# A change to a kernel

A Trainium2 kernel in raw Bass. Each change is traced through the code before it is run; then its result is given, and at the end why.

## The inputs

From the reference program:

~~~python
D_MODEL = 1024
BATCH = 1
SEQ = 256
DEPTH = 2
CHUNK = 64
N_META = 16
N_PAD = CHUNK - N_META
N_MIXERS = 2
RMS_EPS = 1e-6
L2_EPS = 1e-6
GDN_QK_HEADS = 8
GDN_V_HEADS = 16
GDN_HEAD_DIM = 128
GDN_CONV = 4
GDN_KEY_DIM = GDN_QK_HEADS * GDN_HEAD_DIM
GDN_VAL_DIM = GDN_V_HEADS * GDN_HEAD_DIM
GDN_QKV_DIM = 2 * GDN_KEY_DIM + GDN_VAL_DIM
GDN_IN = GDN_QKV_DIM + GDN_VAL_DIM + 2 * GDN_V_HEADS
ML_HEADS = 4
ML_QK_DIM = 128
ML_V_DIM = 256
ML_GATE_CAP = 15.0
ML_QK_TOT = ML_HEADS * ML_QK_DIM
ML_V_TOT = ML_HEADS * ML_V_DIM
ML_IN = 2 * ML_QK_TOT + 2 * ML_V_TOT + 2 * ML_HEADS
FFN_DIM = 2816
FFN_CONV = 3
N_GDN_LAYERS = (DEPTH + 1) // 2
N_ML_LAYERS = DEPTH // 2
MEM_LEN = 256
POOL_GROUPS = 4
POOL_WINDOWS = (2, 4, 8, 16)
POOL_WIDTH = D_MODEL // 2
POOL_GC = POOL_WIDTH // POOL_GROUPS
N_HEADS = 8
HEAD_DIM = 64
ATTN_WIDTH = N_HEADS * HEAD_DIM
IDX_HEADS = 8
IDX_DIM = 64
TOPK_MAX = 256
Q_BLOCK = 128
ATTN_SCALE = HEAD_DIM ** -0.5
MEM_HEADS = 4
MEM_HEAD_DIM = 128
def setup_inputs(seed=0):
    out = dict(first_inputs(seed))
    for name, value in second_inputs(seed + 1).items():
        if name != "x":
            out[name + "_2"] = value
    return out
def setup_inputs(seed=0):
    import zlib
    import numpy as np
    out = dict(_drawn_inputs(seed))
    spreads = {}
    factors = {'ffn_conv_b': 3.852,
     'norm_g_2': 7.088,
     'pool_scale_2': 8.0,
     'mem_norm_g_2': 8.0,
     'rel_bias_2': 2.898}
    for name, (base, spread) in spreads.items():
        noise = np.random.default_rng([zlib.crc32(name.encode()), seed]).standard_normal(out[name].shape)
        drawn = base * np.exp(spread * noise) if base else spread * noise
        out[name] = __import__('jax').numpy.asarray(drawn.astype(out[name].dtype))
    for name, factor in factors.items():
        out[name] = (out[name] * factor).astype(out[name].dtype)
    return out
~~~

## The kernel

This version passes the check below. Parts that the changes do not touch are left out, as marked.

~~~python
from contextlib import ExitStack
import numpy as np
import concourse.bass as bass
from concourse import mybir
F32 = mybir.dt.float32
F32R = mybir.dt.float32r
ALU = mybir.AluOpType
ACT = mybir.ActivationFunctionType
AX = mybir.AxisListType.X
D = 1024
KD = 8
T = 272
# ... lines 13 to 29 left out
       ("one", 1), ("invc", 64)]
VOFF = {}
NV = 0
# ... lines 33 to 40 stand in the diff
    COFF[_n] = NC_
    NC_ += _c
BETA, G_, NG, EG, NEG_EG, EKT, EGL = range(7)
SHARED = [
    ("gdn_core_pe", "gtr gcs ss kt kT2p vtr gb kk ks qs tr kv av otr"),
# ... lines 46 to 52 stand in the diff
    ("ml_dve", "tgb lfn bb cc0 cc MM mrow fm2 WD vt hh pf hnd hT hL"),
    ("aside_pe", "rel mtr"),
    ("aside_act", "msq mss mH"),
# ... lines 56 to 58 left out
    ("end_pe", "xt sum fin"),
    ("end_act", "xs rxs fina"),
]
# ... lines 62 to 68 stand in the diff
    def fresh(self):
        self.dry, self.count = False, {}
    def sem(self, name):
# ... lines 72 to 74 left out
    def inc(self, *events, by=1):
        name = SEM.get(events[0][0], events[0][0])
        self.count[name] = self.count.get(name, 0) + by
        for e in events:
            self.value[e] = (name, self.count[name])
        return (events if self.dry else self.sem(name)), by
class Gate:
    def __init__(self, eng, events, dry):
        self.eng, self.events, self.dry, self.seen = eng, events, dry, {}
    def wait_ge(self, *event):
        if self.dry:
            self.eng.due.append(event)
            return
        name, v = self.events.value[event]
        if self.seen.get(name, 0) < v:
            self.seen[name] = v
            self.eng.wait_ge(self.events.sem(name), v)
class Clock:
    def __init__(self, fixed, each, when):
        self.at, self.fixed, self.each, self.when = 0.0, fixed, each, when
# ... lines 95 to 97 left out
    def spend(self, us, lag=0.0):
        self.open.append((self.due, us, lag, []))
        self.due = []
        return self
    def then_inc(self, events, by):
        self.open[-1][3].extend(events)
# ... lines 104 to 110 left out
        return len(self.open) < n
    def matmul(self, out, lhsT, rhs, start=True, stop=True):
        n, m = size(rhs), size(lhsT)
# ... lines 114 to 121 stand in the diff
            self.table = f
        return self.spend(0.19 + 0.84e-3 * size(out) + 1.3 * load + 0.19 * (accum_out is not None))
    def reciprocal(self, out, in_):
        return self.spend(0.14 + 6.3e-3 * size(out))
    def max(self, out, in_):
        return self.spend(0.15 + 1.04e-3 * size(in_))
# ... lines 128 to 159 left out
    def get(self, *key):
        if self.gate.dry:
            i = self.idle.pop(0)
            self.table[key] = i, self.free.get(i, [])
        i, free = self.table[key]
        for e in free:
            self.gate.wait_ge(*e)
        return i
    def put(self, i, *events):
        self.free[i] = list(events)
        self.idle.append(i)
def size(ap):
    n = 1
    for x in ap.shape[1:]:
        n *= x
    return n
def weave(flow, programs, clocks, start):
# ... lines 177 to 186 left out
    def spawn(*names):
        live.extend([n, pe.at] for n in names)
# ... lines 189 to 207 left out
    main = ("main",)
# ... lines 209 to 224 left out
def replay(flow):
    def run(tasks):
        gens = {}
        for name in flow:
            if name not in gens:
                gens[name] = tasks[name[0]](*name[1:])
            next(gens[name], None)
    return run
def build(nc, arr):
    plan = []
    with ExitStack() as ctx:
        ev = Events(ctx, nc)
        inc = ev.inc
        def sb(name, shape, dt=F32):
# ... lines 239 to 257 left out
        psum = [ctx.enter_context(nc.psum_tensor(f"ps{i}", [128, 512], F32)) for i in range(8)]
# ... lines 259 to 277 left out
        def C(name, a=0, n=None):
            o = COFF[name] + a
            return cst[:, o:o + (n if n is not None else dict(CST)[name] - a)]
# ... lines 281 to 283 left out
        ident, U, NM, ones = C("ident"), C("U"), C("NM"), C("ones")
# ... lines 285 to 287 left out
        def bcm(ap, n):
            p, a = ap.shape
            return ap.unsqueeze(1).broadcast_to([p, n, a])
        def four(ap, a=4):
            return ap.rearrange("p (a b) -> p a b", a=a)
# ... lines 293 to 299 stand in the diff
        qkT = [al(4, T) for _ in range(3)]
        vT = al(4, T)
# ... lines 302 to 308 left out
        ktoks = [al(3, 256) for _ in range(2)]
        kT2s = [al(2, T) for _ in range(2)]
# ... lines 311 to 316 stand in the diff
        first = [four(flat[:, 512 * n:512 * n + 512]) for n in range(4)]
        RB = [dict(zip(("vn", "vs", "oo", "rr"), first))] + \
             [{"rr": W[c]["E"], "vn": W[c]["T"], "vs": W[c]["Ca"], "oo": W[c]["Cb"], "tm": W[c]["Lt"]} for c in (1, 2)]
        oH, oL = al(16, T, r=True, at=16 * T), al(16, T, r=True, at=32 * T)
        def GS(c, n, P, h=0, m=16):
# ... lines 322 to 388 left out
        mHs.append(al(KD, N, r=True, at=m2))
        mLs.append(al(KD, N, r=True, at=m1))
# ... lines 391 to 400 left out
        def ps(*key):
            return psum[bank[key][0]]
# ... lines 403 to 419 left out
        def tensor(pe, run, dry):
            w = Gate(pe, ev, dry)
            done = set()
# ... lines 423 to 427 left out
            def spawn(*names):
                if dry:
                    dry[-1](*names)
            def room(banks, n):
                while dry and len(banks.idle) < n:
                    yield WAIT
# ... lines 434 to 449 left out
            def mm(out, lhsT, rhs, start=True, stop=True):
                return pe.matmul(out, lhsT, rhs, start=start, stop=stop)
# ... lines 452 to 563 left out
            def gates():
# ... lines 565 to 586 left out
            def vtr(g):
                for c, (o, P) in enumerate(TT):
# ... lines 589 to 595 left out
                    t.then_inc(*inc(("vtr", g, c)))
# ... lines 597 to 599 left out
            def core(g):
# ... lines 601 to 646 left out
                for c, (o, P) in enumerate(TT):
# ... lines 648 to 650 left out
                    for j in range(2):
                        mm(psum[b][0:P, j * P:(j + 1) * P], kT2[:, j, o:o + P], kT2[:, j, o:o + P])
                    for j in range(2):
                        t = mm(psum[b][0:P, (2 + j) * P:(3 + j) * P], kT2[:, j, o:o + P], Q[:, j, o:o + P])
                    t.then_inc(*inc(("kk", g, c)))
# ... lines 656 to 662 stand in the diff
                    yield from until("inv", g, c)
                    yield from until("vtr", g, c)
                    w_, B = W[c], RB[c]
                    if c == 0:
                        r = four(vtok[0:P, 0, :])
                    else:
# ... lines 669 to 681 left out
                        done.add(("vuse", g, c))
                        r = B["rr"][0:P]
                        yield 1.2
                        bg.put(bq, ("tm", g, c))
# ... lines 686 to 691 stand in the diff
                        w.wait_ge("rr", g, c)
                    for h in range(4):
                        t = mm(psum[b][0:P, h * 128:(h + 1) * 128], w_["Tt"][0:P, h, :], r[:, h, :])
                    t.then_inc(*inc(("tr", g, c)))
                    if c == 0:
                        done.add(("vuse", g, c))
# ... lines 698 to 714 left out
            def inv(g, c):
                o, P = TT[c]
                w_ = W[c]
# ... lines 718 to 720 left out
                w.wait_ge("C", g, c, 1)
# ... lines 722 to 728 left out
                while s < P:
                    Cx = w_["Cb"] if n % 2 == 0 else w_["Ca"]
                    yield from room(bg, 1)
                    b = bg.get("cm", g, c, s)
                    w.wait_ge("C", g, c, s)
                    w.wait_ge("T", g, c, s // 2)
                    for h in range(4):
                        t = mm(psum[b][0:P, h * P:(h + 1) * P], Cx[0:P, h, :], w_["T"][0:P, h, :])
                    t.then_inc(*inc(("cm", g, c, s)))
# ... lines 738 to 767 stand in the diff
                w_, B = W[c], RB[c]
                yield from room(bg, 1)
# ... lines 770 to 792 left out
            def gdn():
# ... lines 794 to 850 left out
            def rel():
# ... lines 852 to 860 left out
            def mls():
# ... lines 862 to 974 left out
            def index(l):
                for x, Wd in ((0, 128), (1, 256)):
                    for h in range(8):
                        yield from room(bg, 1)
                        b = bg.get("ix", l, x, h)
                        w.wait_ge("iqa", l, 3)
                        w.wait_ge("iqd", l, 2)
                        w.wait_ge("ik", l)
                        mm(psum[b][:, 0:Wd], half(iqT, h)[:, h // 2, x * 128:(x + 1) * 128],
                           half(ikT, h)[:, 0:Wd]).then_inc(*inc(("ix", l, x, h)))
                        bg.put(b, ("rl", l, x, h))
                        yield 0.8
                    for r in range(8):
                        yield 0.9
                    done.add(("madd", l, x))
# ... lines 990 to 1188 left out
            def last():
                for x in range(2):
                    b = bg.get("sum", x)
                    for k in range(KD):
                        w.wait_ge("sqp" if k % 4 == 3 else "sqa", "x1", k)
# ... lines 1194 to 1208 left out
            def main():
# ... lines 1210 to 1239 left out
                    bg2.idle, bg2.free = [6, 7], bg.free
                    bg.idle = [3, 4, 5]
                yield from second(0)
# ... lines 1243 to 1249 stand in the diff
            dums = [0]
            def split(q):
                u, raw, hi, _ = splits(q)
# ... lines 1253 to 1255 left out
                act.activation(hi, raw, ACT.Copy, bias=0.0, scale=1.0).then_inc(*inc(("hi", q)))
            feed = Feed(split)
            def a(out, in_, f, bias=0.0, scale=1.0, accum=None):
                return act.activation(out, in_, f, bias=bias, scale=scale, accum_out=accum)
# ... lines 1260 to 1269 left out
            def scale(i, k, hs, g, n):
                w.wait_ge("php" if k >= 6 else "ph", i, k // 2)
                a(mixT[:, k, 0:n], hs[:, k, :], ACT.Copy, scale=V("norm_w" if i != "xn0" else "ng2", g + k)).then_inc(*inc(("sca", i, k)))
            def highs(i, n, x=mixT):
                for j in range(4):
                    s = slice(2 * j, 2 * j + 2)
                    w.wait_ge("nm", i, j)
                    a(aH[:, s, 0:n], x[:, s, 0:n], ACT.Copy).then_inc(*inc(("nhi", i, j)))
# ... lines 1278 to 1300 left out
            def gates():
# ... lines 1302 to 1304 left out
                b = ps("gates")
                w.wait_ge("tile", "gates")
# ... lines 1307 to 1323 left out
            def vtr(g):
                for c, (o, P) in enumerate(TT):
                    if g:
                        w.wait_ge(*(("rr", g - 1, c) if c else ("tr", g - 1, 0)))
                    w.wait_ge("vtr", g, c)
                    a(vtok[0:P, c, :], ps("vtr", g, c)[0:P, :], ACT.Copy).then_inc(*inc(("vtok", g, c)))
                    yield
            def core(g):
# ... lines 1332 to 1348 left out
                for j in range(2):
                    w.wait_ge("kT2p", g, j)
                    a(kT2s[g % 2][:, j, :], ps("kT2", g, j)[:, 0:T], ACT.Copy).then_inc(*inc(("kT2", g, j)))
# ... lines 1352 to 1354 left out
                for c, (o, P) in enumerate(TT):
                    w.wait_ge("E", g, c)
                    a(W[c]["E"][0:P], W[c]["E"][0:P], ACT.Exp).then_inc(*inc(("Ee", g, c)))
                for _ in range(6 + 4 + 5 + 2):
                    yield
            def inv(g, c):
# ... lines 1361 to 1364 left out
                while s < P:
                    yield
                    w.wait_ge("cm", g, c, s)
                    w.wait_ge("At", g, c)
                    a(W[c]["E"][0:P], four(ps("cm", g, c, s)[0:P, 0:4 * P]), ACT.Copy).then_inc(*inc(("M", g, c, s)))
                    yield
# ... lines 1371 to 1376 stand in the diff
                yield
                w.wait_ge("oo", g, c)
# ... lines 1379 to 1390 left out
            def gdn():
                yield
                for ph, tiles in enumerate(GDN_TILES):
# ... lines 1394 to 1406 left out
                    for m, (kind, x) in enumerate(tiles):
                        for k in range(KD):
                            feed.take(128)
                            if k == KD - 1:
                                yield
                                flush()
                                if kind < 3:
# ... lines 1414 to 1416 left out
                                    if ph and m >= 4:
                                        w.wait_ge("vtr", ph - 1, 2)
                                    dst = qkT[ph % 3][:, m, :] if m < 4 else vT[:, m - 4, :]
                                    w.wait_ge("tile", f"gdn{ph}", m)
                                    a(dst, ps(f"gdn{ph}", m)[:, 0:T], ACT.Copy, scale=V("gconv", 4 * x + 3)).then_inc(*inc(("cv", ph, m)))
                                    if m % 4 == 3:
                                        late.append((kind, m))
                                else:
                                    gz = x // 4
                                    if x % 2:
                                        if gz == 2:
                                            w.wait_ge("vtr", 3, 2)
# ... lines 1429 to 1431 left out
                                        w.wait_ge("tile", f"gdn{ph}", m)
                                        a((vT if gz == 2 else szT)[:, x % 4, :], ps(f"gdn{ph}", m)[:, 0:T],
                                          ACT.Copy).then_inc(*inc(("zc", x)))
# ... lines 1435 to 1473 left out
            def mls():
# ... lines 1475 to 1566 left out
            def index(l):
                for x, Wd in ((0, 128), (1, 256)):
                    for h in range(8):
                        n = 8 * x + h
                        if n >= 2:
                            w.wait_ge("ia", l, (n - 2) // 8, (n - 2) % 8)
                        w.wait_ge("ix", l, x, h)
                        a(rl[h % 2][:, 0:Wd], ps("ix", l, x, h)[:, 0:Wd], ACT.Relu).then_inc(*inc(("rl", l, x, h)))
                        yield
                    for r in range(8):
                        yield
# ... lines 1578 to 1619 left out
            def second(l):
# ... lines 1621 to 1669 left out
                for br in range(3):
                    for m in range(KD):
# ... lines 1672 to 1681 left out
                        for k in range(4):
                            feed.take(128)
                            if k == 3 and br == 2:
                                w.wait_ge("pm", l, 2, m)
                                a(gH[:, m, :], sq[:, m, 0:N], ACT.Copy).then_inc(*inc(("gH", l, m)))
                            yield
                        ng += 1
                for m in range(KD):
                    for k in range(KD):
                        feed.take(128)
                        if k == KD - 1:
# ... lines 1693 to 1695 left out
                            if l == 0:
                                a(xg[:, m, :], xT[:, m, :], ACT.Copy, scale=V("ng2", 8 + m)).then_inc(*inc(("sca", "x0", m)))
                            else:
                                a(sq[:, m, 0:N], xT[:, m, :], ACT.Copy, scale=V("fg2", m)).then_inc(*inc(("xs", m)))
                        yield
            def last():
# ... lines 1702 to 1704 left out
                for k2 in range(2):
                    for x in range(2):
                        o_ = fin[:, x, k2 * 512:(k2 + 1) * 512]
                        if x:
                            w.wait_ge("rx", 1)
                            w.wait_ge("fin", 1, k2)
                            a(o_, ps("fin", 1, k2)[:, :], ACT.Copy, scale=rx[:, 3:4]).then_inc(*inc(("fina", k2)))
# ... lines 1712 to 1716 left out
            def main():
# ... lines 1718 to 1721 left out
                for k in range(KD):
# ... lines 1723 to 1725 left out
                    a(mixT[:, k, :], hsT[:, k, :], ACT.Copy, scale=V("norm_w", k)).then_inc(*inc(("sca", "in", k)))
# ... lines 1727 to 1737 left out
                add_norm("ml", "f1n", "mln", 48, N + 2, hsT[:, :, LATE:T])
                yield from ffn("f1", N + 2, 2, 1)
                yield from second(0)
                yield from second(1)
                last()
# ... lines 1743 to 1749 stand in the diff
            def split(q):
                u, raw, hi, lo = splits(q)
                if low_on(q) == "lo_dve":
                    w.wait_ge("hi", q)
                    dve.tensor_tensor(lo, raw, hi.bitcast(F32), ALU.subtract).then_inc(*inc(("lo_dve", q)))
            feed = Feed(split)
            def tt(out, x, y, op):
                return dve.tensor_tensor(out, x, y, op)
            def stt(out, x, s, y, op0, op1):
                return dve.scalar_tensor_tensor(out=out, in0=x, scalar=s, in1=y, op0=op0, op1=op1)
            def ts(out, x, s1, op0, s2=None, op1=None):
                if op1 is None:
                    return dve.tensor_scalar(out, x, s1, None, op0)
                return dve.tensor_scalar(out, x, s1, s2, op0, op1)
            def cp(out, x):
                return dve.tensor_copy(out, x)
            def root(i, n):
                w.wait_ge("ssq", i)
                dve.reciprocal(rsts[RST[i]][:, 0:n], ssr[:, 0:n]).then_inc(*inc(("rst", i)))
            def pair(x, j, n):
                return x[:, 2 * j:2 * j + 2, 0:n]
            def norm(i, n, x=mixT):
                root(i, n)
                r2 = bcm(rsts[RST[i]][:, 0:n], 2)
                def low(j):
                    w.wait_ge("nhi", i, j)
                    tt(pair(aL, j, n), pair(x, j, n), pair(aH, j, n).bitcast(F32), ALU.subtract).then_inc(*inc(("nlo", i, j)))
# ... lines 1777 to 1791 left out
                def add(j):
                    w.wait_ge("pmm", i, j)
                    tt(hs[:, 2 * j:2 * j + 2, :], hs[:, 2 * j:2 * j + 2, :], pair(mixT, j, n), ALU.add).then_inc(*inc(("ph", i, j)))
# ... lines 1795 to 1809 left out
            def gates():
# ... lines 1811 to 1842 left out
            def vtr(g):
                for c in range(3):
                    yield
            def core(g):
# ... lines 1847 to 1871 left out
                for c, (o, P) in enumerate(TT):
                    yield
                    w_ = W[c]
# ... lines 1875 to 1886 left out
                for c, (o, P) in enumerate(TT):
                    B = RB[c]
                    if c:
# ... lines 1890 to 1898 left out
                        tt(B["tm"][0:P], four(ps("qs", g, c)[0:P, :]), bc(GS(c, EG, P, hv, 4), 128), ALU.mult).then_inc(*inc(("tm", g, c)))
                    yield
                    w.wait_ge("tr", g, c)
                    tt(B["vn"][0:P], four(ps("tr", g, c)[0:P, :]), bc(GS(c, BETA, P, hv, 4), 128), ALU.mult).then_inc(*inc(("vn", g, c)))
# ... lines 1903 to 1911 left out
                    if c == 0:
                        cp(S[:, :, :], four(b[:, :])).then_inc(*inc(("S", g, 0)))
# ... lines 1914 to 1919 left out
            def inv(g, c):
                o, P = TT[c]
                w_ = W[c]
                w.wait_ge("C", g, c, 1)
                tt(w_["Tt"][0:P], bcm(ident[0:P, 0:P], 4), w_["Ca"][0:P], ALU.subtract).then_inc(*inc(("Tts", g, c, 1)))
                yield
                w.wait_ge("ct", g, c)
                tt(w_["T"][0:P], bcm(ident[0:P, 0:P], 4), four(ps("ct", g, c)[0:P, 0:4 * P]), ALU.subtract).then_inc(*inc(("T", g, c, 1)))
                yield
                s = 2
                while s < P:
# ... lines 1931 to 1933 left out
                    if 2 * s < P:
                        w.wait_ge(*(("x1", g, c, s) if P == 128 else ("x2", g, c, s)))
                        w.wait_ge("T", g, c, s // 2)
                        b = ps("x1", g, c, s)[0:P, 0:4 * P] if P == 128 else ps("x2", g, c, s)[0:P, 4 * P:8 * P]
                        tt(w_["T"][0:P], w_["T"][0:P], four(b), ALU.subtract).then_inc(*inc(("T", g, c, s)))
                    w.wait_ge("x2", g, c, s)
                    w.wait_ge("Tts", g, c, s // 2)
# ... lines 1941 to 1946 stand in the diff
                oo = B["oo"]
                rq4 = rqk[0:P, c, 0:2].unsqueeze(2).broadcast_to([P, 2, 2])
                f4 = lambda n: four(fac[0:P, c, 4 * n:4 * n + 4], 2)
                yield
                bv = four(ps("av", g, c)[0:P, :])
                w.wait_ge("av", g, c)
                if c == 0:
                    if g:
                        w.wait_ge("oT", g - 1, c)
                    cp(oo[0:P], bv).then_inc(*inc(("oo", g, c)))
# ... lines 1957 to 1974 left out
                if g == 3:
                    w.wait_ge("otr", g, c)
                    w.wait_ge("zs", 3)
# ... lines 1978 to 1983 stand in the diff
                    def flush():
                        for gz in late:
# ... lines 1986 to 1992 left out
                    for m, (kind, x) in enumerate(tiles):
                        for k in range(KD):
                            feed.take(128)
                            if k == KD - 1:
# ... lines 1997 to 2005 left out
                                else:
                                    gz = x // 4
                                    if x % 2 == 0:
                                        if gz == 2:
                                            w.wait_ge("vtr", 3, 2)
# ... lines 2011 to 2013 left out
                                        w.wait_ge("tile", f"gdn{ph}", m)
                                        cp((vT if gz == 2 else szT)[:, x % 4, :], b[:, 0:T]).then_inc(*inc(("zd", x)))
# ... lines 2016 to 2020 left out
                for g in range(3):
# ... lines 2022 to 2024 left out
                    tt(oL[:, x, :], oT[:, x, :], oH[:, x, :].bitcast(F32), ALU.subtract).then_inc(*inc(("oL", g)))
# ... lines 2026 to 2040 left out
            def rel():
# ... lines 2042 to 2045 left out
                    cp(rrep[:, h, :], ps("rel", h)[:, 0:511]).then_inc(*inc(("rrep", h)))
                    if h < 7:
                        yield
            def mls():
# ... lines 2050 to 2169 left out
            def index(l):
                for x, Wd in ((0, 128), (1, 256)):
                    a_ = acc[:, 0:Wd]
                    if x:
                        w.wait_ge("madd", l, 0)
                    cp(a_, C("adm", 0, 128) if x == 0 else C("adm", 128, 256)).then_inc(*inc(("ai", l, x)))
                    w.wait_ge("iw", l)
                    for h in range(8):
                        w.wait_ge("rl", l, x, h)
                        w.wait_ge(*(("ia", l, x, h - 1) if h else ("ai", l, x)))
                        stt(a_, rl[h % 2][:, 0:Wd], iw[:, x, h:h + 1], a_, ALU.mult, ALU.add).then_inc(*inc(("ia", l, x, h)))
                        yield
                    for r in range(8):
                        w.wait_ge(*(("ir", l, x, 2 * r - 1) if r else ("ia", l, x, 7)))
                        dve.max(mx8, a_).then_inc(*inc(("ir", l, x, 2 * r)))
                        w.wait_ge("ir", l, x, 2 * r)
                        dve.match_replace(a_, mx8, a_, MARK).then_inc(*inc(("ir", l, x, 2 * r + 1)))
                        yield
                    w.wait_ge("ir", l, x, 15)
                    ts(madd[x], a_, MARK, ALU.not_equal, s2=NEG, op1=ALU.mult).then_inc(*inc(("madd", l, x)))
# ... lines 2190 to 2257 left out
            def second(l):
# ... lines 2259 to 2310 left out
                for g in range(4):
# ... lines 2312 to 2316 left out
                    tt(yL[0][:, g, :], zz[:, g, :], yH[0][:, g, :].bitcast(F32), ALU.subtract).then_inc(*inc(("y0", l, g)))
                    yield
                ng = 0
                for br in range(3):
                    for m in range(KD):
# ... lines 2322 to 2324 left out
                        for k in range(4):
                            feed.take(128)
                            if k == 3:
# ... lines 2328 to 2336 left out
                                if br == 2:
                                    w.wait_ge("gH", l, m)
                                    tt(gL[:, m, :], sq[:, m, 0:N], gH[:, m, :].bitcast(F32), ALU.subtract).then_inc(*inc(("gL", l, m)))
# ... lines 2340 to 2348 left out
            def last():
# ... lines 2350 to 2353 left out
                for k2 in range(2):
                    w.wait_ge("fin", 0, k2)
                    ts(fin[:, 0, k2 * 512:(k2 + 1) * 512], ps("fin", 0, k2)[:, :], rx[:, 2:3], ALU.mult).then_inc(*inc(("find", k2)))
            def main():
                for k in range(KD):
                    w.wait_ge("xt", k)
                    cp(hsT[:, k, :], ps("xt", k)[:, 0:T]).then_inc(*inc(("hs0", k)))
# ... lines 2361 to 2366 left out
                add_norm("gdn", "f0n", T, hsT)
                yield from ffn("f0", T, 0)
                add_norm("f0", "mln", T, hsT)
                yield from mlstm()
                add_norm("ml", "f1n", N + 2, hsT[:, :, LATE:T])
                yield from ffn("f1", N + 2, 1)
# ... lines 2373 to 2379 stand in the diff
            def split(q):
                u, raw, hi, lo = splits(q)
                if low_on(q) == "lo_pool":
                    w.wait_ge("hi", q)
                    pool.tensor_tensor(lo, raw, hi.bitcast(F32), ALU.subtract).then_inc(*inc(("lo_pool", q)))
            feed = Feed(split)
            def tt(out, x, y, op):
                return pool.tensor_tensor(out, x, y, op)
            def pair(x, j, n):
                return x[:, 2 * j:2 * j + 2, 0:n]
            def norm(i, n, x=mixT):
                for j in (1, 3):
                    w.wait_ge("nhi", i, j)
                    tt(pair(aL, j, n), pair(x, j, n), pair(aH, j, n).bitcast(F32), ALU.subtract).then_inc(*inc(("nlop", i, j)))
            def residual(mix, i, n, hs, weight, g):
                w.wait_ge("rst", mix)
                w.wait_ge("mxs", mix, 7)
                tt(pair(mixT, 3, n), pair(mixT, 3, n), bcm(rsts[RST[mix]][:, 0:n], 2), ALU.mult).then_inc(*inc(("pmp", i)))
# ... lines 2398 to 2410 left out
            def gates():
# ... lines 2412 to 2415 left out
            def steps(n):
                return lambda *a: iter([None] * n)
            def inv(g, c):
                o, P = TT[c]
                w_ = W[c]
                def mask(dst, s):
                    tt(w_[dst][0:P], w_["Lt"][0:P], lmask(s, P), ALU.mult).then_inc(*inc(("C", g, c, s)))
                w.wait_ge("Lt", g, c)
# ... lines 2424 to 2428 left out
                while s < P:
                    if 2 * s < P:
                        if s == 2:
                            w.wait_ge("ct", g, c)
                            w.wait_ge("Tts", g, c, 1)
                        else:
                            w.wait_ge("cm", g, c, s // 2)
                        mask("Ca" if n % 2 == 0 else "Cb", 2 * s)
                    for _ in range(4):
# ... lines 2438 to 2443 stand in the diff
                    late = []
                    def flush():
                        for gz in late:
# ... lines 2447 to 2465 left out
                tt(oL[:, 12:16, :], oT[:, 12:16, :], oH[:, 12:16, :].bitcast(F32), ALU.subtract).then_inc(*inc(("oLp", 3)))
            def ffn(name, n, drop):
                def later(m):
# ... lines 2469 to 2472 left out
                    if m >= 2 and m % 2 == 0 or m == 2 * NF - 1:
                        j = (m - 1) // 2
                        w.wait_ge("fH", name, j)
                        tt(fL[:, j, 0:n], ct[(2 * j + 1) % 6][:, 0:n], fH[:, j, 0:n].bitcast(F32), ALU.subtract).then_inc(*inc(("fLp", name, j)))
# ... lines 2477 to 2486 left out
            def rel():
# ... lines 2488 to 2493 left out
            def mem():
                w.wait_ge("php", "f1n", 3)
# ... lines 2496 to 2516 left out
            def second(l):
# ... lines 2518 to 2568 left out
                if l == 0:
                    w.wait_ge("gL", l, 7)
                    pool.dma_start(sq[:, :, 0:N], mscr).then_inc(*inc(("ml",), by=16))
                for m in range(KD):
                    for k in range(KD):
                        feed.take(128)
                        if k == KD - 1:
# ... lines 2576 to 2578 left out
                            if l == 0 and m in (1, 3, 5):
                                w.wait_ge("sqa", "x0", m if m != 3 else 2)
                                if m == 3:
                                    w.wait_ge("sqp", "x0", 3)
                                tt(mixT[:, m - 1, 0:N], mixT[:, m - 1, 0:N], mixT[:, m, 0:N], ALU.add).then_inc(*inc(("sqm", "x0", m - 1)))
# ... lines 2584 to 2592 left out
            def main():
# ... lines 2594 to 2606 left out
                residual("f0", "mln", T, hsT, "norm_w", 32)
                norm("mln", T)
                yield from mlstm()
                residual("ml", "f1n", N + 2, hsT[:, :, LATE:T], "norm_w", 48)
                norm("f1n", N + 2)
# ... lines 2612 to 2618 stand in the diff
            w = Gate(sp, ev, dry)
            sp.dma_start(xt[0:16, 0, :], arr["meta_tokens"]).then_inc(*inc(("xl", 0), by=16))
            for c in (1, 2):
# ... lines 2622 to 2631 left out
        when, start, programs = {}, [0], []
# ... lines 2633 to 2657 left out
def constants():
    c = np.zeros((128, NC_), np.float32)
    p = np.arange(128)[:, None]
    j = np.arange(128)[None, :]
    def put(name, a, off=0):
        c[:a.shape[0], COFF[name] + off:COFF[name] + off + a.shape[1]] = a
    put("ident", (p == j) * 1.0)
    put("U", (p <= j) * 1.0)
# ... lines 2666 to 2672 stand in the diff
    put("adm", np.where(s < ((p + 128) // 64 + 1) * 64, 0.0, NEG), 128)
    return c
def buckets():
    rel = np.arange(511) - 255
    n = np.abs(rel)
# ... lines 2678 to 2683 left out
    def put(name, x):
        v[:x.shape[0], VOFF[name]:VOFF[name] + x.shape[1]] = x
# ... lines 2686 to 2739 left out
~~~

## The check

Each version is built for the chip and then run in the instruction-level simulator with its race detector on. The run must end, and the outputs must be finite and agree with the reference within bounds. A version can fail by a data race, a semaphore race, a deadlock, NaN or inf, wrong values, a read of memory that it has not written, or a refusal by the build. The simulator fills memory that was never written with NaN and refuses most reads of bytes that still belong to an earlier tile. The race detector takes semaphore waits and drains, with what follows from them, as order. Queue order serves between TensorE's matmuls and transposes, except in the row-tile case below; on another engine it does not order a compute instruction's write after an earlier compute instruction's read, whatever the distance. It also counts as data races, when nothing orders them, two engines on one PSUM bank and 32-partition quadrant, reads included; two matmuls from different row tiles of one tiling mode into one bank and quadrant; and two Pool instructions in which different Q7 cores both read or both write the same 16 partitions, the cores being counted from each operand's start partition. A wait on an engine's compute instruction covers its earlier compute instructions. Most reads of SBUF or PSUM bytes last written under another tensor's name are refused, padding included.

## Change 1, to the kernel above

~~~diff
--- before.py
+++ after.py
@@ -33,8 +33,8 @@
 for _n, _c in VEC:
     VOFF[_n] = NV
     NV += _c
-LV = [1, 2, 4, 8, 16, 32, 64]
-CST = [("ident", 128), ("ones", 128), ("U", 128), ("NM", T), ("lm", 128 * len(LV)), ("adm", 384)]
+LV = [1, 2, 4, 8, 16]
+CST = [("ident", 128), ("ones", 128), ("U", 128), ("NM", T), ("lm", 32 * len(LV)), ("id32", 32), ("adm", 384)]
 COFF = {}
 NC_ = 0
 for _n, _c in CST:
@@ -46,7 +46,9 @@
     ("gdn_core_act", "ga1 ga2 gac geg gs3 tsq rqs kT2 vtok Ee of of2 oT"),
     ("gdn_core_dve", "gd1 gd2 gdx gng gek gs1 gs2 rq ktok E At Lt S vn vs rr tm oo of0 of1 of3 of4 on oT3"),
     ("inverse_pe", "ct cm x1 x2"),
-    ("inverse_dve", "T Tts"),
+    ("inverse_act", "M La T64 Td"),
+    ("inverse_dve", "T Tts Ld"),
+    ("inverse_pool", "C"),
     ("ffn_act", "fi fs fH"),
     ("ml_pe", "cct mb mqk mvt pr hb"),
     ("ml_act", "lia lfa lfe lfl mtok me pa pq hn hH"),
@@ -62,7 +64,7 @@
 SEM = {kind: name for name, kinds in SHARED for kind in kinds.split()}
 TABLES = (ACT.Exp, ACT.Ln, ACT.Sqrt, ACT.Silu, ACT.Sigmoid, ACT.Tanh)
 WAIT = "wait"
-RST = {n: (i + 1) % 2 for i, n in enumerate(("in","gdn","f0n","f0","mln","ml","f1n","f1","xn0","x0"))}
+RST = {n: (i + 1) % 2 for i, n in enumerate(("in", "gdn", "f0n", "f0", "mln", "ml", "f1n", "f1", "xn0", "x0"))}
 class Events:
     def __init__(self, ctx, nc):
         self.ctx, self.nc, self.dry, self.sems, self.count, self.value = ctx, nc, True, {}, {}, {}
@@ -114,8 +116,8 @@
         if rhs.dtype == F32R:
             return self.spend(max(0.107, n * 0.4625e-3))
         return self.spend(2 * max(0.025, m / 1.2e3, 2 * n / 2.4e3))
-    def transpose(self, out, in_, ident):
-        return self.spend(max(0.025, in_.shape[0] / 1.2e3))
+    def transpose(self, out, in_, ident=None):
+        return self.spend(max(0.025, in_.shape[0] / 1.2e3) if ident is not None else 0.1 + 1.04e-3 * size(in_))
     def activation(self, out, in_, f, bias=0.0, scale=1.0, accum_out=None):
         load = f in TABLES and f != self.table
         if load:
@@ -293,7 +295,9 @@
         def half(ap, h):
             return ap[64 * (h % 2):64 * (h % 2) + 64]
         def lmask(s, P):
-            return bcm(C("lm", 128 * LV.index(s), 128)[0:P, 0:P], 4)
+            return bcm(C("lm", 32 * LV.index(s), 32)[0:P, 0:min(P, 32)], 4)
+        def quad(ap, q, n=1):
+            return ap[32 * q:32 * (q + n)]
         xt = al(3, D)
         top[0] = 0
         oT = al(16, T)
@@ -311,6 +315,15 @@
         vtok = al(3, 512)
         rqks = [al(3, 4) for _ in range(2)]
         W = [{n: al(4, P) for n in ("E", "Lt", "At", "T", "Tt", "Ca", "Cb")} for o, P in TT]
+        TR = []
+        for w_ in W:
+            t_, ca, cb = (w_[n][:, :, :].rearrange("p a b -> p (a b)") for n in ("T", "Ca", "Cb"))
+            if t_.shape[1] == 512:
+                C_ = {s: four(x) for s, x in zip(LV, [ca[:, 128 * n:128 * n + 128] for n in range(4)] + [cb[:, 0:128]])}
+                TR.append({"T": four(t_[:, 0:128]), "Tt": four(t_[:, 128:256]), "T64": four(t_[:, 256:512]), "C": C_,
+                           "L": four(cb[:, 128:256]), "M": four(cb[:, 256:384]), "M64": four(cb[:, 256:512])})
+            else:
+                TR.append(None)
         S = four(sq[:, :, :].rearrange("p a b -> p (a b)")[:, 1088:1600])
         flat = mixT[:, :, :].rearrange("p a b -> p (a b)")
         fac = four(flat[:, 2048:2096], 3)
@@ -656,7 +669,7 @@
                     yield 0.5
                     bg.put(b, ("At", g, c))
                     yield 0.3
-                spawn(("inv", g, 0), ("inv", g, 1), ("inv", g, 2))
+                spawn(("inv", g, 0), ("tri", g, 1), ("tri", g, 2))
                 if g:
                     yield from until("rec", g - 1)
                 for c, (o, P) in enumerate(TT):
@@ -686,6 +699,8 @@
                     yield from room(bg, 1)
                     b = bg.get("tr", g, c)
                     w.wait_ge("Tts", g, c, P // 2)
+                    if c:
+                        w.wait_ge("Td", g, c)
                     if c == 0:
                         w.wait_ge("vtok", g, 0)
                     else:
@@ -738,30 +753,86 @@
                     yield 0.2
                     bg.put(b, ("M", g, c, s))
                     yield 0.9
-                    last = 2 * s >= P
-                    yield from room(bg, 1 if last or P < 128 else 2)
-                    b2 = bg.get("x2", g, c, s)
-                    out, b = psum[b2][:, 4 * P:8 * P] if P < 128 else None, None
+                    yield from room(bg, 1)
+                    b = bg.get("x2", g, c, s)
                     w.wait_ge("M", g, c, s)
                     w.wait_ge("Tts", g, c, s // 2)
-                    if not last:
-                        if P == 128:
-                            b = bg.get("x1", g, c, s)
-                            out = psum[b]
+                    if 2 * s < P:
                         for h in range(4):
-                            t = mm(out[0:P, h * P:(h + 1) * P], w_["Tt"][0:P, h, :], w_["E"][0:P, h, :])
-                        if b is not None:
-                            t.then_inc(*inc(("x1", g, c, s)))
+                            mm(psum[b][0:P, (4 + h) * P:(5 + h) * P], w_["Tt"][0:P, h, :], w_["E"][0:P, h, :])
                     for h in range(4):
-                        t = mm(psum[b2][0:P, h * P:(h + 1) * P], w_["E"][0:P, h, :], w_["Tt"][0:P, h, :])
+                        t = mm(psum[b][0:P, h * P:(h + 1) * P], w_["E"][0:P, h, :], w_["Tt"][0:P, h, :])
                     t.then_inc(*inc(("x2", g, c, s)))
                     yield 0.2
-                    if b is not None:
-                        bg.put(b, ("T", g, c, s))
-                    bg.put(b2, ("Tts", g, c, s))
+                    bg.put(b, ("Tts", g, c, s))
                     yield 1.2
                     s *= 2
                     n += 1
+                done.add(("inv", g, c))
+            def tri(g, c):
+                R, Lt, Tt = TR[c], W[c]["Lt"], W[c]["Tt"]
+                yield 1.4
+                for s in LV[1:]:
+                    yield from room(bg, 1)
+                    b = bg.get("cm", g, c, s)
+                    w.wait_ge("C", g, c, s)
+                    w.wait_ge("T", g, c, s // 2)
+                    for h in range(4):
+                        for q in range(4):
+                            t = mm(quad(psum[b], q)[:, h * 32:h * 32 + 32], quad(R["C"][s], q)[:, h, :], quad(R["T"], q)[:, h, :])
+                    t.then_inc(*inc(("cm", g, c, s)))
+                    bg.put(b, ("M", g, c, s))
+                    yield 0.9
+                    yield from room(bg, 1)
+                    b = bg.get("x1", g, c, s)
+                    w.wait_ge("M", g, c, s)
+                    w.wait_ge("Tts", g, c, s // 2)
+                    for h in range(4):
+                        for q in range(4):
+                            t = mm(quad(psum[b], q)[:, h * 32:h * 32 + 32], quad(R["Tt"], q)[:, h, :], quad(R["M"], q)[:, h, :])
+                    t.then_inc(*inc(("x1", g, c, s)))
+                    bg.put(b, ("T", g, c, s))
+                    yield 0.9
+                yield from room(bg, 1)
+                b = bg.get("cm", g, c, 32)
+                w.wait_ge("T", g, c, 16)
+                for h in range(4):
+                    for q in (0, 2):
+                        t = mm(quad(psum[b], q + 1)[:, h * 32:h * 32 + 32], quad(Lt, q)[:, h, 32 * q + 32:32 * q + 64],
+                               quad(R["T"], q)[:, h, :])
+                t.then_inc(*inc(("cm", g, c, 32)))
+                bg.put(b, ("M", g, c, 32))
+                yield 0.9
+                yield from room(bg, 1)
+                b = bg.get("x2", g, c, 32)
+                w.wait_ge("M", g, c, 32)
+                w.wait_ge("Tts", g, c, 16)
+                for h in range(4):
+                    for q in (1, 3):
+                        mm(quad(psum[b], q - 1)[:, h * 32:h * 32 + 32], quad(R["M"], q)[:, h, :], quad(R["Tt"], q)[:, h, :])
+                for h in range(4):
+                    t = mm(quad(psum[b], 1)[:, 128 + h * 32:160 + h * 32], quad(R["Tt"], 1)[:, h, :], quad(R["M"], 1)[:, h, :])
+                t.then_inc(*inc(("x2", g, c, 32)))
+                bg.put(b, ("T", g, c, 32))
+                yield 0.9
+                yield from room(bg, 1)
+                b = bg.get("cm", g, c, 64)
+                w.wait_ge("T", g, c, 32)
+                w.wait_ge("T64", g, c)
+                w.wait_ge("Td", g, c)
+                for h in range(4):
+                    t = mm(psum[b][64:128, h * 64:h * 64 + 64], Lt[0:64, h, 64:128], R["T64"][0:64, h, :])
+                t.then_inc(*inc(("cm", g, c, 64)))
+                bg.put(b, ("M", g, c, 64))
+                yield 0.9
+                yield from room(bg, 1)
+                b = bg.get("x2", g, c, 64)
+                w.wait_ge("M", g, c, 64)
+                for h in range(4):
+                    t = mm(psum[b][0:64, h * 64:h * 64 + 64], R["M64"][64:128, h, :], Tt[64:128, h, 64:128])
+                t.then_inc(*inc(("x2", g, c, 64)))
+                bg.put(b, ("Tts", g, c, 64))
+                yield 0.6
                 done.add(("inv", g, c))
             def out(g, c):
                 o, P = TT[c]
@@ -1243,7 +1314,7 @@
                 yield from second(1)
                 last()
                 assert feed.u + 1 == NUNIT and feed.col == UNIT, (feed.u, feed.col)
-            run({"main": main, "gates": gates, "core": core, "vtr": vtr, "inv": inv, "out": out, "rel": rel, "mls": mls,
+            run({"main": main, "gates": gates, "core": core, "vtr": vtr, "inv": inv, "tri": tri, "out": out, "rel": rel, "mls": mls,
                  "mem": mem, "index": index, "heads": heads, "mheads": mheads, "att": att, "matt": matt, "regain": regain})
         def scalar(act, run, dry):
             w = Gate(act, ev, dry)
@@ -1371,6 +1442,36 @@
                     yield
                     yield
                     s *= 2
+            def tri(g, c):
+                R, Lt, Tt = TR[c], W[c]["Lt"], W[c]["Tt"]
+                w.wait_ge("Lt", g, c)
+                for q in range(2):
+                    t = a(quad(R["L"], q), quad(Lt, q)[:, :, 32 * q:32 * q + 32], ACT.Copy)
+                t.then_inc(*inc(("La", g, c)))
+                yield
+                for s in LV[1:]:
+                    w.wait_ge("cm", g, c, s)
+                    a(R["M"], four(ps("cm", g, c, s)[:, 0:128]), ACT.Copy).then_inc(*inc(("M", g, c, s)))
+                    yield
+                    yield
+                w.wait_ge("cm", g, c, 32)
+                for q in (1, 3):
+                    t = a(quad(R["M"], q), four(quad(ps("cm", g, c, 32), q)[:, 0:128]), ACT.Copy)
+                t.then_inc(*inc(("M", g, c, 32)))
+                w.wait_ge("T", g, c, 16)
+                for q in range(2):
+                    t = a(quad(R["T64"], q)[:, :, 32 * q:32 * q + 32], quad(R["T"], q), ACT.Copy)
+                t.then_inc(*inc(("T64", g, c)))
+                w.wait_ge("Tts", g, c, 16)
+                for q in range(4):
+                    t = a(quad(Tt, q)[:, :, 32 * q:32 * q + 32], quad(R["Tt"], q), ACT.Copy)
+                t.then_inc(*inc(("Td", g, c)))
+                yield
+                yield
+                w.wait_ge("cm", g, c, 64)
+                a(R["M64"][64:128], four(ps("cm", g, c, 64)[64:128, 0:256]), ACT.Copy).then_inc(*inc(("M", g, c, 64)))
+                yield
+                yield
             def out(g, c):
                 o, P = TT[c]
                 B = RB[c]
@@ -1743,7 +1844,7 @@
             def rel():
                 for _ in range(9):
                     yield
-            run({"main": main, "gates": gates, "core": core, "vtr": vtr, "inv": inv, "out": out, "rel": rel, "mls": mls,
+            run({"main": main, "gates": gates, "core": core, "vtr": vtr, "inv": inv, "tri": tri, "out": out, "rel": rel, "mls": mls,
                  "mem": mem, "index": index, "heads": heads, "mheads": mheads, "att": att, "matt": matt, "regain": regain})
         def vector(dve, run, dry):
             w = Gate(dve, ev, dry)
@@ -1941,6 +2042,40 @@
                     tt(w_["Tt"][0:P], w_["Tt"][0:P], four(ps("x2", g, c, s)[0:P, 0:4 * P]), ALU.subtract).then_inc(*inc(("Tts", g, c, s)))
                     yield
                     s *= 2
+            def tri(g, c):
+                R, Lt, Tt = TR[c], W[c]["Lt"], W[c]["Tt"]
+                w.wait_ge("Lt", g, c)
+                for q in (2, 3):
+                    t = cp(quad(R["L"], q), quad(Lt, q)[:, :, 32 * q:32 * q + 32])
+                t.then_inc(*inc(("Ld", g, c)))
+                dve.memset(R["T64"][0:32, :, 32:64], 0.0)
+                w.wait_ge("C", g, c, 1)
+                tt(R["Tt"], bcm(C("id32"), 4), R["C"][1], ALU.subtract).then_inc(*inc(("Tts", g, c, 1)))
+                w.wait_ge("Tts", g, c, 1)
+                dve.transpose(R["T"].rearrange("p a b -> p (a b)"), R["Tt"].rearrange("p a b -> p (a b)")).then_inc(*inc(("T", g, c, 1)))
+                yield
+                for s in LV[1:]:
+                    yield
+                    w.wait_ge("x1", g, c, s)
+                    w.wait_ge("T", g, c, s // 2)
+                    tt(R["T"], R["T"], four(ps("x1", g, c, s)[:, 0:128]), ALU.subtract).then_inc(*inc(("T", g, c, s)))
+                    w.wait_ge("T", g, c, s)
+                    w.wait_ge("Tts", g, c, s // 2)
+                    dve.transpose(R["Tt"].rearrange("p a b -> p (a b)"), R["T"].rearrange("p a b -> p (a b)")).then_inc(*inc(("Tts", g, c, s)))
+                    yield
+                yield
+                w.wait_ge("x2", g, c, 32)
+                b = ps("x2", g, c, 32)
+                w.wait_ge("T64", g, c)
+                ts(quad(R["T64"], 1)[:, :, 0:32], four(quad(b, 1)[:, 128:256]), -1.0, ALU.mult)
+                for q in (0, 2):
+                    t = ts(quad(Tt, q)[:, :, 32 * q + 32:32 * q + 64], four(quad(b, q)[:, 0:128]), -1.0, ALU.mult)
+                t.then_inc(*inc(("T", g, c, 32)))
+                yield
+                yield
+                w.wait_ge("x2", g, c, 64)
+                ts(Tt[0:64, :, 64:128], four(ps("x2", g, c, 64)[0:64, 0:256]), -1.0, ALU.mult).then_inc(*inc(("Tts", g, c, 64)))
+                yield
             def out(g, c):
                 o, P = TT[c]
                 B, rqk = RB[c], rqks[g % 2]
@@ -1978,6 +2113,9 @@
                     stt(oT[:, 12:16, o:o + P], four(ps("otr", g, c)[:, 0:4 * P]), V("gnw", 0), szT[:, :, o:o + P], ALU.mult,
                         ALU.mult).then_inc(*inc(("oT3", g, c)))
             def gdn():
+                for c in (1, 2):
+                    for q in range(1, 4):
+                        dve.memset(quad(W[c]["Tt"], q)[:, :, 0:32 * q], 0.0)
                 yield
                 for ph, tiles in enumerate(GDN_TILES):
                     late = []
@@ -2373,7 +2511,7 @@
                 yield from second(0)
                 yield from second(1)
                 last()
-            run({"main": main, "gates": gates, "core": core, "vtr": vtr, "inv": inv, "out": out, "rel": rel, "mls": mls,
+            run({"main": main, "gates": gates, "core": core, "vtr": vtr, "inv": inv, "tri": tri, "out": out, "rel": rel, "mls": mls,
                  "mem": mem, "index": index, "heads": heads, "mheads": mheads, "att": att, "matt": matt, "regain": regain})
         def gpsimd(pool, run, dry):
             w = Gate(pool, ev, dry)
@@ -2438,6 +2576,18 @@
                         yield
                     s *= 2
                     n += 1
+            def tri(g, c):
+                R = TR[c]
+                w.wait_ge("La", g, c)
+                w.wait_ge("Ld", g, c)
+                for s in LV:
+                    tt(R["C"][s], R["L"], lmask(s, 128), ALU.mult).then_inc(*inc(("C", g, c, s)))
+                yield
+                for s in LV[1:]:
+                    yield
+                    yield
+                for _ in range(4):
+                    yield
             def gdn():
                 yield
                 for ph, tiles in enumerate(GDN_TILES):
@@ -2612,7 +2762,7 @@
                 yield from ffn("f1", N + 2, 2)
                 yield from second(0)
                 yield from second(1)
-            run({"main": main, "gates": gates, "core": steps(22), "vtr": steps(3), "inv": inv, "out": steps(6), "rel": rel,
+            run({"main": main, "gates": gates, "core": steps(22), "vtr": steps(3), "inv": inv, "tri": tri, "out": steps(6), "rel": rel,
                  "mls": steps(200), "mem": mem, "index": steps(40), "heads": heads, "mheads": steps(20), "att": steps(2),
                  "matt": steps(2), "regain": steps(9)})
         def sync(sp, dry):
@@ -2666,7 +2816,8 @@
     put("NM", np.where(np.arange(T)[None, :] >= p, 0.0, NEG))
     for n, s in enumerate(LV):
         m = (p // (2 * s) == j // (2 * s)) & ((p // s) % 2 == 0) & ((j // s) % 2 == 1)
-        put("lm", m * 1.0, n * 128)
+        put("lm", m.reshape(4, 32, 4, 32)[np.arange(4), :, np.arange(4)].reshape(128, 32) * 1.0, n * 32)
+    put("id32", (p % 32 == np.arange(32)[None, :]) * 1.0)
     put("ones", np.ones((128, 128)))
     put("adm", np.where(j < (p // 64 + 1) * 64, 0.0, NEG))
     s = np.arange(256)[None, :]
~~~

### Trace

1. Hunks, in order.
 - `LV` shrinks to five sizes, and `CST` gets a packed `lm` (32 columns per size) and `id32`.
 - `SHARED` gains `inverse_act` ("M La T64 Td") and `inverse_pool` ("C"), and `Ld` joins `inverse_dve`. `RST` changes spacing only. `Clock.transpose` takes an optional identity.
 - `lmask` slices 32 columns, and `quad` is new. `TR` makes views inside `W[c]["T"]`, `["Ca"]` and `["Cb"]`.
 - Core spawns `tri` for c=1,2, and `tr` waits on `Td`.
 - PE `inv` loses its P=128 branch.
 - `tri` is added on PE, Act, DVE and Pool.
 - DVE `gdn` zeroes part of `Tt`. `constants` packs the masks.

2. Mask constants. `m.reshape(4,32,4,32)[arange(4), :, arange(4)]` has advanced indices split by a slice, so it gives (4,32,32), the four diagonal blocks, and then (128,32). For c=0 with P=16, `lmask` takes `[0:16, 0:16]` of block 0, the same values as before. That loop uses sizes 1, 2, 4, 8, all in `LV`. `put("id32", ...)` fills 128×32. `C` takes its offsets from `COFF`, so they follow.

3. `TR` layout for P=128, in 512 columns. T holds T 0:128, Tt 128:256 and T64 256:512. Ca holds C[1], C[2], C[4], C[8]. Cb holds C[16] 0:128, L 128:256, M 256:384 and M64 256:512. M and M64 overlap. Can M64 be written while PE still reads M? The M64 write waits on `cm 64`, which PE issues after `x2 32`, the last reader of M. A wait on an engine's compute instruction covers its earlier compute instructions, so that closes.

4. Row tiles and banks. In the trips s=2..16, row tile q writes `quad(psum[b], q)`, one row tile per quadrant. `cm 32`: rows 0 and 2 write quadrants 1 and 3. `x2 32`: row 1 writes quadrants 0 and 1, row 3 writes quadrant 2. `cm 64`: rows 0:64 write 64:128, and `x2 64` the reverse. No quadrant of one bank gets two row tiles within a step. Each bank goes back with its reader's event: `M` for cm, `T` for x1 and `x2 32`, `Tts` for `x2 64`. The next `get` waits on it. The Trainium skill allows tile starts at 0/32/64/96 and ties them to the operands' partitions; the operands match.

5. Start flags. Every matmul keeps `start=True`. The Trainium skill says that clears written-bits without clearing data; no output here accumulates, so the earlier columns of the bank survive.

6. Algebra. `Tts 1` is id32 − C[1]. The DVE transpose works on independent 32×32 blocks, and four heads of 32 columns by four quadrants is exactly that grid, so T is its transpose. Trip s: M = CᵀT, x1 = TtᵀM = TM, T −= TM, then Tt = Tᵀ. At 32, the L block (q+1,q) times T_q lands in quadrant q+1, then MᵀTt_q goes to quadrants 0 and 2, negated into Tt columns 32:64 and 96:128. `mm(Tt_1, M_1)` gives T64's lower-left. At 64: L21·T11, then M64ᵀ·Tt[64:128, 64:128], negated into Tt[0:64, 64:128]. The unmasked off-diagonal blocks of `Lt` are those the old masks kept whole.

7. Is every byte of `Tt` written before `tr`? Quadrant q has columns 0:32q zeroed in `gdn` and the diagonal from `Td`. Quadrants 0 and 2 get 32:64 and 96:128, and rows 0:64 get 64:128. That covers all 128 columns. `RB` does not alias `Tt`, so the zeros last over groups. `tr` waits on `Tts 64`, which covers the memsets, and on `Td`.

8. T64: quadrant 0 columns 32:64 come from the memset, both diagonals from Act, quadrant 1 columns 0:32 from DVE. `cm 64` waits on `T 32`, `T64` and `Td`. L gets quadrants 0,1 from Act and 2,3 from DVE, and Pool waits on both `La` and `Ld`.

9. DVE hazards inside `tri`. Writing T at s=4 follows the s=2 transpose that read T: DVE waits on `x1 4`, issued after PE waited on `Tts 2`. PE's read of T in `cm 4` is earlier on PE. The transpose into Tt follows `x1`, PE's last reader. Act's write of M at s=4 waits on `cm 4`, after `x1 2`. Each closes with a printed wait.

10. Step order, against a cycle. PE issues `cm 2` in step 2, and `cm 32`, `x2 32`, `cm 64`, `x2 64` in steps 10 to 13. Act takes `cm 32` in step 10 and `cm 64` in 12; DVE takes `x2 32` in 11 and `x2 64` in 13. Act's `T64` and `Td` need `T 16` and `Tts 16`, issued on DVE in step 9. Nothing waits on a later step of its own producer.

11. Semaphores. `La`, `M`, `T64` and `Td` are all incremented by Act, `C` by Pool, and `Ld`, `T`, `Tts` by DVE. One engine per shared name, so values rise in that engine's order.

12. `inv` at P=16: x2 always uses one bank, the T part in columns 64:128. DVE still reads it under `("x2", ...)`, and the release `Tts` comes after that read on DVE. The removed `x1` event has no waiter left, since `P == 128` no longer reaches `inv`.

13. After `tri`: `tm` overwrites `Lt`, now last read by PE in `cm 64`. The printed `until("inv", g, c)` precedes the recurrence on PE; the `qs` issue and wait are left out. `vn` overwrites the T region after waiting on `tr`, which follows PE's `Td` wait and its last T64 read.

14. Across groups: La, Ld, the T64 memset and Pool's C writes reuse bytes that were `oo`, `vn` and `vs` of group g−1. They wait on `Lt` at least. Old Pool masks wrote Ca and Cb after `Lt` too, with five lines left out before their loop, and DVE's waits before writing `Lt` are left out as well. Whether PE's `otr` read of Cb is covered through `Lt` cannot be settled from the printed lines. The T writes also lose the old wait on `ct`.

15. Forecast. No printed line leads to a failure: algebra, coverage, row tiles and in-group hazards all close. The riskiest new access is Act's and DVE's write of L into Cb, the former `oo`. `w.wait_ge("Lt", g, c)` is the line it rests on, with its upstream unseen. If it failed, it would fail as a data race. A pass is the likelier result.

Verdict before the run: it passes the check (chance of passing: 73 in 100).

### Result

The version passed the check. It also gave the right result on a Trainium2 chip.

## Why change 1 passed

A near version failed with a data race:

~~~text
RaceCondition: Serialization hazard (Pool instruction with Q7 core 2 writing SBUF partitions 32-47 then Pool instruction with Q7 core 0 writing SBUF partitions 32-47): the earlier instruction is Pool instruction #17 and engine Pool is only synchronized with Pool instructions through #11 when the current instruction issues; two Q7 cores both reading, or both writing, the same 16 SBUF partitions at the same time can corrupt data and hang the Pool engine (seen on trn2 hardware). Make the Pool engine wait for the earlier instruction's completion before it issues the current one.
Earlier instruction:
[cut]
~~~

From that version to this one (the hunks that bear on the fault; 2 others are left out):

~~~diff
--- before.py
+++ after.py
@@ -1463,4 +1463,8 @@
                     t = a(quad(R["T64"], q)[:, :, 32 * q:32 * q + 32], quad(R["T"], q), ACT.Copy)
                 t.then_inc(*inc(("T64", g, c)))
+                w.wait_ge("Tts", g, c, 16)
+                for q in range(4):
+                    t = a(quad(Tt, q)[:, :, 32 * q:32 * q + 32], quad(R["Tt"], q), ACT.Copy)
+                t.then_inc(*inc(("Td", g, c)))
                 yield
                 yield
@@ -2045,4 +2049,5 @@
                     t = cp(quad(R["L"], q), quad(Lt, q)[:, :, 32 * q:32 * q + 32])
                 t.then_inc(*inc(("Ld", g, c)))
+                dve.memset(R["T64"][0:32, :, 32:64], 0.0)
                 w.wait_ge("C", g, c, 1)
                 tt(R["Tt"], bcm(C("id32"), 4), R["C"][1], ALU.subtract).then_inc(*inc(("Tts", g, c, 1)))
@@ -2109,4 +2114,7 @@
                         ALU.mult).then_inc(*inc(("oT3", g, c)))
             def gdn():
+                for c in (1, 2):
+                    for q in range(1, 4):
+                        dve.memset(quad(W[c]["Tt"], q)[:, :, 0:32 * q], 0.0)
                 yield
                 for ph, tiles in enumerate(GDN_TILES):
@@ -2579,15 +2587,7 @@
                     yield
                     yield
-                pool.memset(R["T64"][0:32, :, 32:64], 0.0)
-                w.wait_ge("Tts", g, c, 16)
-                for q in range(4):
-                    t = pool.tensor_copy(quad(Tt, q)[:, :, 32 * q:32 * q + 32], quad(R["Tt"], q))
-                t.then_inc(*inc(("Td", g, c)))
                 for _ in range(4):
                     yield
             def gdn():
-                for c in (1, 2):
-                    for q in range(1, 4):
-                        pool.memset(quad(W[c]["Tt"], q)[:, :, 0:32 * q], 0.0)
                 yield
                 for ph, tiles in enumerate(GDN_TILES):
~~~

The place most easily broken is Pool. The deciding rule is in the message and the check: Q7 cores are counted from each operand's start partition, and queue order does not protect two Pool instructions in which different cores write the same 16 partitions.

In the near version, Pool ran `pool.memset(quad(W[c]["Tt"], q)[:, :, 0:32 * q], 0.0)` for q=1 to 3. At q=1 the output starts at partition 32, so core 0 writes 32-47. An earlier instruction starting at 0 and covering those partitions writes them with core 2. That is the message's pair: core 2, then core 0, with Pool synchronized only through #11 while #17 was open. The message names neither line. The current one is likely the q=1 memset in `gdn`, and #17 likely a full-height Pool operation before it. The `tri` copies at q=1 also start at 32.

Here those memsets, the T64 memset and the diagonal copies run on DVE and Act. Pool's `tri` keeps only `tt(R["C"][s], R["L"], lmask(s, 128), ALU.mult)`, whose operands all start at partition 0, so one core always owns the same 16 partitions.

The trace in hindsight. The forecast was right. Steps 4, 6, 7, 9 and 10 carry it: row tiles, algebra, coverage of `Tt`, reuse of T and M, and step order all recount from the printed lines.

What is missing is a check of Pool's core mapping. Step 7 takes the zeroing from `gdn` and the diagonals of `Tt` from `Td`, which step 11 gives to Act, without asking why not Pool, and step 15 names L in Cb as the riskiest access, not this one.

Steps 13 and 14 rested partly on left-out lines: the `qs` wait and DVE's waits before it writes `Lt`. The pass settles, for the simulator, step 14's doubt about L, T64, C and T overwriting `oo`, `vn` and `vs`. The right result on the chip does not by itself prove that order.

To carry over. When a change splits work into 32-partition quadrants, list every Pool instruction whose operand starts above partition 0, and look for a completion wait between it and any Pool instruction that reaches the same partitions from another start.
